# A change to a kernel

A Trainium2 kernel in raw Bass. Each change is traced through the code before it is run; then its result is given, and at the end why.

## The inputs

From the reference program:

~~~python
D_MODEL = 1024
BATCH = 1
SEQ = 256
DEPTH = 2
N_META = 16
N_A_LAYERS = DEPTH // 2
N_B_LAYERS = DEPTH - N_A_LAYERS
N_HEADS = 8
HEAD_DIM = D_MODEL // N_HEADS
N_KV_HEADS = 2
GROUP = N_HEADS // N_KV_HEADS
ROPE_THETA = 500000.0
IDX_HEADS = 4
IDX_DIM = 64
INDEX_TOPK = 256
Q_BLOCK = 128
PEER_HEADS = 8
PEER_QUERY_DIM = 256
PEER_HALF = PEER_QUERY_DIM // 2
N_KEYS = 128
N_EXPERTS = N_KEYS * N_KEYS
PEER_TOPK = 16
PEER_CHUNK = 128
RMS_EPS = 1e-6
A_Q = N_HEADS * HEAD_DIM
A_K = N_KV_HEADS * HEAD_DIM
A_V = N_KV_HEADS * HEAD_DIM
A_QI = IDX_HEADS * IDX_DIM
A_KI = IDX_DIM
A_WI = IDX_HEADS
A_COLS = A_Q + A_K + A_V + A_QI + A_KI + A_WI
A_SPLITS = [A_Q, A_Q + A_K, A_Q + A_K + A_V, A_Q + A_K + A_V + A_QI, A_Q + A_K + A_V + A_QI + A_KI]
kernel_name = "yoco_dsa_stickbreak_peer_meta"
_drawn_inputs = setup_inputs
def setup_inputs(seed: int = 0) -> dict:
    key = jax.random.key(seed)
    ks = jax.random.split(key, 20)
    f32 = jnp.float32
    hd = N_HEADS * HEAD_DIM
    def nrm(k, shape, scale):
        return jax.random.normal(k, shape, f32) * scale
    def gain(k, shape):
        return 1.0 + 0.02 * jax.random.normal(k, shape, f32)
    return {
        "x": nrm(ks[0], (BATCH, SEQ, D_MODEL), 1.0),
        "meta_tokens": nrm(ks[1], (N_META, D_MODEL), 1.0),
        "a_norm": gain(ks[2], (N_A_LAYERS, D_MODEL)),
        "a_w_in": nrm(ks[3], (N_A_LAYERS, D_MODEL, A_COLS), D_MODEL ** -0.5),
        "a_q_norm": gain(ks[4], (N_A_LAYERS, HEAD_DIM)),
        "a_k_norm": gain(ks[5], (N_A_LAYERS, HEAD_DIM)),
        "a_w_o": nrm(ks[6], (N_A_LAYERS, hd, D_MODEL), hd ** -0.5),
        "kv_norm": gain(ks[7], (D_MODEL,)),
        "kv_w": nrm(ks[8], (D_MODEL, 2 * N_KV_HEADS * HEAD_DIM), D_MODEL ** -0.5),
        "b_norm": gain(ks[9], (N_B_LAYERS, D_MODEL)),
        "b_w_q": nrm(ks[10], (N_B_LAYERS, D_MODEL, hd), D_MODEL ** -0.5),
        "b_w_o": nrm(ks[11], (N_B_LAYERS, hd, D_MODEL), hd ** -0.5),
        "ffn_norm": gain(ks[12], (DEPTH, D_MODEL)),
        "peer_w_q": nrm(ks[13], (DEPTH, D_MODEL, PEER_HEADS * PEER_QUERY_DIM), D_MODEL ** -0.5),
        "peer_subkeys": nrm(ks[14], (DEPTH, 2, N_KEYS, PEER_HALF), PEER_HALF ** -0.5),
        "peer_u": nrm(ks[15], (DEPTH, N_EXPERTS, D_MODEL), D_MODEL ** -0.5),
        "peer_v": nrm(ks[16], (DEPTH, N_EXPERTS, D_MODEL), 0.1),
    }
def setup_inputs(seed=0):
    import zlib
    import numpy as np
    out = dict(_drawn_inputs(seed))
    spreads = {}
    factors = {'a_q_norm': 8.0, 'a_k_norm': 8.0, 'kv_norm': 4.544, 'b_norm': 8.0, 'ffn_norm': 5.525}
    for name, (base, spread) in spreads.items():
        noise = np.random.default_rng([zlib.crc32(name.encode()), seed]).standard_normal(out[name].shape)
        drawn = base * np.exp(spread * noise) if base else spread * noise
        out[name] = __import__('jax').numpy.asarray(drawn.astype(out[name].dtype))
    for name, factor in factors.items():
        out[name] = (out[name] * factor).astype(out[name].dtype)
    return out
~~~

## The kernel

This version passes the check below. Parts that the changes do not touch are left out, as marked.

~~~python
from contextlib import ExitStack
import concourse.bass as bass
from concourse import mybir
F32 = mybir.dt.float32
U32 = mybir.dt.uint32
ALU = mybir.AluOpType
ACT = mybir.ActivationFunctionType
AX = mybir.AxisListType
P = 128
D = 1024
KC = D // P
META = 16
TILES = 3
NT = [META, P, P]
OFF = [0, META, META + P]
T = META + 2 * P
KEYS = [META, META + P, T]
HEADS = 8
KV = 2
GROUP = HEADS // KV
IDX_HEADS = 4
TOPK = 64
Q_COLS = HEADS * 128
A_COLS = 1860
EXPERTS = 16384
NKEYS = 128
SEL = 16
GT = 16
SCALE = 128.0 ** -0.5
IDX_SCALE = 1.0 / 16.0
EPS = 1e-6
NEG = -1.0e30
MASKED = -3.0e38
TAKEN = -3.4e38
TAKEN_BELOW = -3.2e38
WB = 6
RING = 8
LAG = 13
TAIL = (9, 11, 13, 15)
XC = META + P
class Chain:
    def __init__(self, eng, sem):
        self.eng, self.sem, self.n = eng, sem, 0
    def mark(self, ins):
        self.n += 1
        ins.then_inc(self.sem, 1)
    def need(self):
        self.eng.wait_ge(self.sem, self.n)
    def do(self, ins):
        self.mark(ins)
        self.need()
def build(nc, x, meta, a_norm, a_w_in, a_q_norm, a_k_norm, a_w_o, kv_norm, kv_w, b_norm, b_w_q, b_w_o,
# ... lines 53 to 55 left out
    with ExitStack() as ctx:
        def sb(name, cols, dt=F32, rows=P):
            return ctx.enter_context(nc.sbuf_tensor(name, [rows, cols], dt))
        def sem(name):
            return ctx.enter_context(nc.semaphore(name))
        bank = ctx.enter_context(nc.psum_tensor("banks", [P, 8, 512], F32))
# ... lines 62 to 75 left out
        QT = qt_t[:, :].rearrange("p (s m n) -> p s m n", s=2, n=XC)
        qm_t = sb("meta_queries_T", 2 * P)
        QM = qm_t[:, :].rearrange("p (c m) -> p c m", c=2)
# ... lines 79 to 81 left out
        XR = xr_t[:, :].rearrange("p (i d) -> p i d", d=D)
        dg_t = sb("diagonals", 16 * P)
        DG = dg_t[:, :].rearrange("p (k m) -> p k m", m=P)
        l_t = sb("logits", GROUP * T)
        L = l_t[:, :].rearrange("p (h k) -> p h k", k=T)
# ... lines 87 to 89 left out
        SC, WK = e_t[:, 0:T], e_t[:, T:2 * T]
# ... lines 91 to 95 left out
        PT = pt_t[:, :].rearrange("p (j m) -> p j m", m=512)
        TMP = pt_t[:, 0:1280]
# ... lines 98 to 100 left out
        PJ = {1: s_t[:, 0:1920], 0: xr_t[:, 0:1920], 2: re_t[:, 256:2176]}
        PJ = {(i, part): a for i, a in PJ.items() for part in ("x", "k", "qa", "qb")}
        PJ[0, "q"], PJ[2, "q"], PJ[2, "k"] = xr_t[:, 0:Q_COLS], xr_t[:, 2 * D:2 * D + Q_COLS], s_t[:, D:D + 1280]
        PJ = {k: a.rearrange("p (b d) -> p b d", d=P) for k, a in PJ.items()}
        JUNK, JUNKQ, TMPX = DG[:, 0:8, :], DG[:, 8:16, :], dg_t[:, D:D + 160]
        XH = sb("x_norm", D)
        grow = sb("ffn_gain_row", D)
        V_t = sb("values", TILES * 256)
        V = V_t[:, :].rearrange("p (i d) -> p i d", d=256)
# ... lines 110 to 115 left out
        WI = WI_t[:, :].rearrange("p (i h) -> p i h", i=TILES)
        BIAS = sb("bias", T)
        BIAS0 = sb("bias_T0", META)
        LATER = sb("later", T + 1)
        rope_t = sb("rope", TILES * 48)
        RO = rope_t[:, :].rearrange("p (i c) -> p i c", c=48)
# ... lines 122 to 131 left out
        XS = sb("select_tokens", P)
        XSEL = sb("tokens_of_rows", META)
        S1 = sb("scores_left", 2 * P)
        top = sb("top_values", 32)
        top_i = sb("top_index", 32, U32)
        top_f = sb("top_index_f", 32)
        cand = sb("candidates", 256)
        cand2 = S1
        best = sb("best", SEL)
        pick = sb("pick", SEL, U32)
        pick_a = sb("pick_a", 2 * SEL, U32)
        pick_f = sb("pick_f", 2 * SEL)
        OH = sb("one_hot", 2 * 256)
        id_f = sb("id_f", 3 * SEL)
        IDS = [sb(f"ids{p}", SEL, U32) for p in range(4)]
        nb0 = sb("minus_best", 1)
        GE = sb("gate_exp", SEL)
        GS = sb("gate_sum", 2)
        GA = [sb(f"gates{p}", SEL) for p in range(4)]
        DOT = [sb(f"dots{p}", SEL) for p in range(2)]
        GL = sb("gelu", SEL)
        AV = [sb(f"activations{p}", SEL) for p in range(2)]
        SSQ = sb("sum_squares", 11)
        MS = sb("mean_squares", 11)
        RT = sb("roots", 11)
        RS = sb("rstd", 11)
# ... lines 158 to 172 left out
        s_ev = sem("s_ev")
# ... lines 174 to 222 left out
        s_gexp = sem("s_gexp")
        s_ids = sem("s_ids")
        s_dots = sem("s_dots")
        s_gelu = sem("s_gelu")
        s_act = sem("s_act")
# ... lines 228 to 233 left out
        NORM = {("a", 1): 0, ("a", 0): 1, ("a", 2): 2, ("f0", 1): 3, ("f0", 0): 4, ("f0", 2): 5,
                ("b", 0): 6, ("b", 1): 7, ("f1", 1): 8, ("b", 2): 9, ("f1", 2): 10}
        XTC = [2, 4, 6, 8, 10, 12, 14, 18, 20, 24, 26]
        GAIN = {"a": 0, "kv": 1, "b": 2, "f0": 3, "f1": 4}
        PARTS = {p: n + 1 for n, p in enumerate(((1, "x"), (0, "x"), (0, "k"), (1, "k"), (1, "qa"), (1, "qb"),
                                                 (2, "x"), (2, "k"), (2, "q"), (0, "q")))}
        EVICTED = {p: n + 1 for n, p in enumerate(((1, "x"), (0, "x"), (1, "qa"), (1, "qb"), (2, "x"), (2, "q"), (0, "q")))}
        COPIED = {0: 1, 1: 2, 2: 3}
        NORMED = {p: n + 1 for n, p in enumerate(((0, "k"), (1, "k"), (1, "qa"), (1, "qb"), (2, "k"), (2, "q"), (0, "q")))}
        INDEXED = {1: 1, 0: 2, 2: 3}
        TURNED = {p: n + 1 for n, p in enumerate(("x", "k", (1, "qa"), (1, "qb"), (2, "x"), (2, "k"), (2, "q"), (0, "q")))}
        WITH_Q = {(1, "qa"): 1, (1, "qb"): 2, (2, "q"): 3, (0, "q"): 4}
        KEPT = {"x": 1, "k": 2, (2, "x"): 3, (2, "k"): 4}
        ATT = {(0, 1): 0, (0, 0): 1, (0, 2): 2, (1, 1): 3, (1, 2): 4}
        STEPS = {(0, 1): 0, (0, 2): 24, (1, 1): 48, (1, 2): 84}
        WO_FIRST = (0, 1, 4, 5, 2, 3, 6, 7)
        STREAM = [("a_wo", m) for m in WO_FIRST] + [("pq0", m) for m in range(16)] + \
# ... lines 251 to 253 left out
        EVENTS = {}
        for _l, _i in ((0, 1), (0, 2), (1, 1), (1, 2)):
            for _k, _m in ((("pq", 4),) if _l == 0 else (("kv", 2), ("bq", 2), ("pq", 4))):
                for _q in range(_m):
                    EVENTS[_l, _i, _k, _q] = len(EVENTS)
        SCORES = {}
        for _l, _i, _n in ((0, 1, 4), (0, 2, 4), (0, 0, 1), (1, 1, 4), (1, 2, 4)):
            for _q in range(_n):
                SCORES[_l, _i, _q] = len(SCORES)
        WO_CHUNK = {(0, 1): 0, (0, 2): 2, (1, 1): 4, (1, 2): 6}
        PBANK = {(1, "x"): 3, (0, "x"): 7, (0, "k"): 6, (1, "k"): 2, (1, "qa"): 0, (1, "qb"): 1, (2, "x"): 7, (2, "k"): 7,
                 (2, "q"): 6, (0, "q"): 6}
        PCOLS = {"x": (1536, A_COLS), "k": (1024, 1536), "qa": (0, 512), "qb": (512, 1024)}
        def turn_bank(l, i, g, j):
            return 2 - 2 * g + j if (l, i) == (0, 1) else (0, 4, 5)[j]
        def pv_bank(l, i, g):
            return 4 if (l, i) == (0, 1) else 3
        def logit_banks(l, i, g):
            n, keys = NT[i], KEYS[i]
            if (l, i) == (0, 1):
                return bank[:n, 2 - 2 * g:4 - 2 * g, :].rearrange("p b (t k) -> p (b t) k", k=256)[:, :, :keys]
            return bank[:n, 0:4, :keys]
        def weights_at(l, i, g):
            return XH[:, :].rearrange("p (j m) -> p j m", m=512) if (l, i, g) == (0, 1, 1) else PT
        def logits_at(l, i, g):
            return R4 if (l, i, g) == (0, 1, 1) else L
        PTD = {(0, 1): 0, (0, 2): 2, (1, 1): 4, (1, 2): 6}
        FIN = {(0, 1): 1, (0, 0): 2, (0, 2): 3, (1, 1): 4, (1, 2): 5}
        HEAD_RANGE = {"q": (0, 8), "qa": (0, 4), "qb": (4, 8), "k": (8, 10)}
        def first_block(l, i, kind):
            at = {"wo": 0, "pq": 8} if l == 0 else {"kv": 0, "bq": 4, "wo": 12, "pq": 20}
            return STEPS[l, i] + at[kind]
        GROUPS = ([(0, 1, j) for j in range(8)] + [(0, 0, 0)] + [(0, 2, j) for j in range(8)] +
                  [(1, 1, j) for j in range(8)] + [(1, 2, j) for j in range(8)])
        NG = len(GROUPS)
        ROUTE_STEPS = 9
        ROUTE_AT = {}
        for _m in range(1, NG):
            for _p in range(ROUTE_STEPS):
                _at = (15 if _m == 2 else max(16 * (_m - 1) - 3, 0)) + _p
                ROUTE_AT.setdefault(divmod(_at, 16), []).append((_m, _p))
        ENDS = {7: (0, 1), 8: (0, 0), 16: (0, 2), 24: (1, 1), 32: (1, 2)}
        X_BANKS = ((110, 127, (0, 1), (0, 0, 0)), (131, 143, (0, 0), None), (147, 189, (0, 2), None),
                   (263, 271, (0, 2), (1, 1, 3)), (275, 317, (1, 1), None),
                   (391, 399, (1, 1), (1, 2, 3)), (403, 527, (1, 2), None))
        XP = bank[:, 0:2, :].rearrange("p b n -> p (b n)")
        X_ROWS = {(0, 1): 1, (0, 0): 2, (0, 2): 3, (1, 1): 4, (1, 2): 5}
        def half_work(l, i, g, slots):
            return [(k, name, l, i, g) for k, name in zip(slots, ("logits", "soft_a", "soft_b", "turn", "turned", "pv"))] + \
                ([(slots[2] + 1, "soft_c", l, i, g), (slots[2] + 2, "soft_d", l, i, g)] if l else [])
        def norm_work(k, kind, i):
            return [(k, "norm", kind, i), (k + 1, "xhT", kind, i), (k + 2, "xT", kind, i)]
        def blocks_work(name, what, blocks, slots):
            return [(k, name, *what, m) for m, k in zip(blocks, slots, strict=True)]
        def attention_a():
            wo, pq = ("wo", (0, 2)), ("pq", (0, 2))
            return ([(2, "pj", 2, "q"), (9, "pj", 0, "q")] +
                    [(k, "pick", 2, range(r, r + 1)) for k, r in zip((9, 10, 11, 12), range(4, 8))] +
                    blocks_work("pq", (0, 1), range(4, 8), (10, 11, 12, 13)) + [(14, "scores", 0, 1, 1)] +
                    [(15, "qk_a", 2, "q"), (15, "qk", 2, "q"), (17, "qk_b", 2, "q"), (18, "qkT", 2, "q"), (18, "qk_out", 2, "q"),
                     (17, "qk_a", 0, "q"), (17, "qk", 0, "q"), (19, "qk_b", 0, "q"), (20, "qkT", 0, "q"), (20, "qk_out", 0, "q")] +
                    blocks_work("pq", (0, 1), range(8, 12), (15, 17, 19, 21)) + [(23, "scores", 0, 1, 2)] +
                    half_work(0, 0, 0, (24, 24, 24, 25, 25, 26)) + half_work(0, 0, 1, (27, 27, 27, 28, 28, 29)) +
                    blocks_work("pq", (0, 1), range(12, 16), (24, 26, 28, 29)) + [(30, "scores", 0, 1, 3)] +
                    half_work(0, 2, 0, (31, 31, 33, 35, 37, 38)) + half_work(0, 2, 1, (40, 40, 42, 44, 46, 47)) +
                    blocks_work(*wo, range(0, 4), (48, 51, 53, 56)) + [(58, "res", 0, 2, 0)] +
                    blocks_work(*wo, range(4, 8), (59, 61, 64, 67)) + [(69, "res", 0, 2, 1)] +
                    norm_work(70, "f0", 0) + [(71, "xrow0"), (72, "xrow", 0, 0)] +
                    norm_work(72, "f0", 2) + [(74, "xrow", 0, 2)] +
                    blocks_work(*pq, range(16), (75, 77, 79, 81, 83, 84, 86, 88, 90, 92, 94, 96, 98, 100, 102, 104)) +
                    [(84, "scores", 0, 2, 0), (91, "scores", 0, 2, 1), (98, "scores", 0, 2, 2), (106, "scores", 0, 2, 3),
                     (106, "scores", 0, 0, 0)])
        def attention_b(i):
            wo, pq = ("wo", (1, i)), ("pq", (1, i))
            return ((norm_work(18, "b", 0) if i == 1 else []) + norm_work(20 if i == 1 else 19, "b", i) +
                    blocks_work("kv", (i,), range(0, 4), (24, 26, 28, 30)) +
                    blocks_work("bq", (i,), range(0, 8), (32, 33, 35, 37, 39, 41, 43, 45)) +
                    half_work(1, i, 0, (47, 47, 51, 55, 57, 58)) + half_work(1, i, 1, (60, 60, 64, 68, 70, 71)) +
                    blocks_work(*wo, range(0, 4), (72, 74, 76, 78)) + [(80, "res", 1, i, 0)] +
                    blocks_work(*wo, range(4, 8), (80, 82, 84, 86)) + [(88, "res", 1, i, 1)] +
                    norm_work(89, "f1", i) + [(91, "xrow", 1, i)] +
                    blocks_work(*pq, range(16), (92, 94, 95, 97, 98, 100, 101, 103, 104, 106, 107, 109, 110, 112, 113, 115)) +
                    [(99, "scores", 1, i, 0), (105, "scores", 1, i, 1), (111, "scores", 1, i, 2), (117, "scores", 1, i, 3)])
        work = {}
        for first, steps in ((0, attention_a()), (9, attention_b(1)), (17, attention_b(2))):
            for slot, *what in steps:
                work.setdefault(GROUPS[first + slot // 16], []).append((slot % 16, *what))
        def gaps(steps, n, slot):
            for k, name, *what in work.get(GROUPS[n], ()):
                if k == slot and name in steps:
                    steps[name](*what)
# ... lines 345 to 349 left out
            def w_in(k, part):
                a, z = PCOLS[part]
                for hf in range(2):
                    c = slice(4 * hf, 4 * hf + 4)
                    w = w_q[:, c, a:z] if a < Q_COLS else w_r[:, c, a - Q_COLS:z - Q_COLS]
                    sp.dma_start(w, w_rows[:, c, a:z]).then_inc(s_win[2 * k + hf], 16)
# ... lines 356 to 414 left out
            def gather(table, ids, k, slot):
                pool.indirect_dma_start(
                    out=ring[:, slot, :], out_offset=None, in_=table,
                    in_offset=bass.IndirectOffsetOnAxis(ap=ids[:, k:k + 1], axis=0)).then_inc(s_ld[slot], 16)
            def u_rows_of(n, k):
                if k == 0:
                    pool.wait_ge(s_ids, n + 1)
                    if n == 0:
                        pool.wait_ge(s_proj, PARTS[2, "k"])
                if 16 * n + k >= RING:
                    pool.wait_ge(s_dots, 16 * n + k + 1 - RING)
                gather(u_rows, IDS[n % 4], k, k % RING)
            def v_rows_of(n, k):
                if n == 0 and k < RING:
                    if k < RING - 1:
                        pool.wait_ge(s_wqu, k + 1)
                    else:
                        pool.wait_ge(s_proj, PARTS[0, "q"])
                if 16 * n + k >= RING:
                    pool.wait_ge(s_vused, 16 * n + k + 1 - RING)
                gather(v_rows, IDS[n % 4], k, RING + k % RING)
# ... lines 436 to 441 left out
        def _(act):
            c = Chain(act, s_actc)
            A = act.activation
            def norm(kind, i):
                k, n = NORM[kind, i], NT[i]
                if k:
                    act.wait_ge(s_xhT, 2 * k)
                if k > 3:
                    act.wait_ge(s_xr, (1, 2, 3, 3, 3, 4, 4)[k - 4])
                if kind == "a":
                    act.wait_ge(s_x[i], 16)
                elif kind == "b":
                    act.wait_ge(s_fin, FIN[0, i])
                else:
                    act.wait_ge(s_res, WO_CHUNK[0 if kind == "f0" else 1, i or 2] + 2)
                A(XH[:n, :], hx[:n, i, :], ACT.Square, accum_out=SSQ[:n, k:k + 1]).then_inc(s_ssq, 1)
                act.wait_ge(s_ms, k + 1)
                A(RT[:n, k:k + 1], MS[:n, k:k + 1], ACT.Sqrt).then_inc(s_root, 1)
                act.wait_ge(s_rstd, k + 1)
                A(XH[:n, :], hx[:n, i, :], ACT.Copy, scale=RS[:n, k:k + 1]).then_inc(s_xh, 1)
# ... lines 462 to 484 left out
            def qk(i, part):
                n, h0, h1 = NT[i], *HEAD_RANGE[part]
                act.wait_ge(s_hms, NORMED[i, part])
                own = hs0 if (i, part) == (0, "q") else hs
                A(own[:n, 20 + h0:20 + h1], own[:n, h0:h1], ACT.Sqrt).then_inc(s_hroot, 1)
            def qk_out(i, part):
                n, (h0, h1) = NT[i], HEAD_RANGE[part]
                act.wait_ge(s_qkT, TURNED[i, part])
                if part in ("qa", "qb"):
                    src = bank[:, 4 if part == "qa" else 5, :].rearrange("p (h n) -> p h n", n=n)
                else:
                    src = bank[:, 0:2, :].rearrange("p b (h n) -> p (b h) n", n=n) if n == P else \
                        bank[:, 0, :8 * n].rearrange("p (h n) -> p h n", n=n)
                A(qT[i][:, h0:h1, :], src, ACT.Copy).then_inc(s_qk, 1)
            def select(i):
                n, keys = NT[i], KEYS[i]
                act.wait_ge(s_idx, i)
                if i == 1:
                    src = bank[:n, 0:2, :].rearrange("p b (t k) -> p t b k", k=256)[:, :, :, :keys]
                    A(R4[:n, :, :keys].rearrange("p (t b) k -> p t b k", b=2), src, ACT.Relu, scale=IDX_SCALE).then_inc(s_relu, 1)
                else:
                    A(R4[:n, 0:3, :keys], bank[:n, 0:3, :keys], ACT.Relu, scale=IDX_SCALE)
                    A(R4[:n, 3, :keys], bank[:n, 6, :keys], ACT.Relu, scale=IDX_SCALE).then_inc(s_relu, 1)
            def soft(l, i, g):
                n, keys, t = NT[i], KEYS[i], ATT[l, i]
                u = 2 * t + g
                act.wait_ge(s_e1, u + 1)
                if l == 0:
                    z = logits_at(l, i, g)[:n, :, :keys]
                    A(z, z, ACT.Exp).then_inc(s_e2, 1)
                else:
                    c.do(A(E4[:n, :, :keys], E4[:n, :, :keys], ACT.Exp, scale=-1.0))
                    A(E4[:n, :, :keys], E4[:n, :, :keys], ACT.Ln, bias=1.0).then_inc(s_e2, 1)
            def soft_d(l, i, g):
                n, keys, u = NT[i], KEYS[i], 2 * ATT[l, i] + g
                act.wait_ge(s_e3, u - 6 + 1)
                A(L[:n, :, :keys], L[:n, :, :keys], ACT.Exp).then_inc(s_probb, 1)
            def turned(l, i, g):
                n, u = NT[i], 2 * ATT[l, i] + g
                act.wait_ge(s_PTp, u + 1)
                A(weights_at(l, i, g)[:n, i, :GROUP * n], bank[:n, turn_bank(l, i, g, i), :GROUP * n], ACT.Copy).then_inc(s_PT, 1)
                if (l, i, g) == (0, 1, 0):
                    A(weights_at(l, i, g)[:META, 0, :GROUP * n], bank[:META, turn_bank(l, i, g, 0), :GROUP * n], ACT.Copy).then_inc(s_PTd, 1)
            def pv(l, i, g):
                n, u = NT[i], 2 * ATT[l, i] + g
                act.wait_ge(s_pv, u + 1)
                A(oT[i][:, GROUP * g:GROUP * (g + 1), :],
                  bank[:, pv_bank(l, i, g), :GROUP * n].rearrange("p (h n) -> p h n", n=n), ACT.Copy).then_inc(s_oT, 1)
            def pq(l, i, m):
                if m % 4 < 3:
                    return
                q, e, se = m // 4, EVENTS[l, i, "pq", m // 4], SCORES[l, i, m // 4]
                w = XC if (l, i) == (0, 2) else P
                b = 2 + 2 * (e % 2)
                act.wait_ge(s_wbu, first_block(l, i, "pq") + m + 1)
                if se:
                    act.wait_ge(s_s, se - 1)
                if (l, i, q) == (0, 1, 0):
                    A(QT[:, 0, 2:4, 0:P], bank[:, b + 1, 0:2 * P].rearrange("p (m n) -> p m n", n=P), ACT.Copy).then_inc(s_ev, 1)
                    return
                src = bank[:, b:b + 2, 0:2 * w].rearrange("p b (m n) -> p b m n", n=w)
                if w == XC:
                    A(QM[:, :, :].rearrange("p c (h t) -> p h c t", t=META)[:, 2 * q:2 * q + 2], src[:, :, :, 0:META], ACT.Copy)
                A(QT[:, q % 2, :, 0:w].rearrange("p (b m) n -> p b m n", b=2), src, ACT.Copy).then_inc(s_ev, 1)
            def scores(l, i, q):
                se = SCORES[l, i, q]
# ... lines 551 to 564 left out
            def first_head():
                act.wait_ge(s_wbu, first_block(0, 1, "pq") + 2)
                A(QT[:, 0, 0:2, 0:P], bank[:, 2, 0:2 * P].rearrange("p (m n) -> p m n", n=P), ACT.Copy).then_inc(s_h0, 1)
                act.wait_ge(s_h0s, 1)
                act.wait_ge(s_rstd, NORM["f0", 1] + 1)
                A(S0[:, 0, :], bank[:, 1, 0:2 * P], ACT.Copy, scale=RS[:, NORM["f0", 1]:NORM["f0", 1] + 1]).then_inc(s_h0S, 1)
            def kv(i, m):
                if m < 3:
                    return
                e = EVENTS[1, i, "kv", 0]
                act.wait_ge(s_wbu, first_block(1, i, "kv") + 4)
                a, w = (0, META + P) if i == 1 else (META + P, P)
                A(kT[:, :, a:a + w], bank[:, 2:4, :w], ACT.Copy).then_inc(s_ev, 1)
                if i == 1:
                    A(V[:META, 0, :], bank[:META, 5, 0:256], ACT.Copy)
                A(V[:, i, :], bank[:, 4, 0:256], ACT.Copy).then_inc(s_ev, 1)
            def bq(i, m):
                if m % 4 < 3:
                    return
                e = EVENTS[1, i, "bq", m // 4]
                act.wait_ge(s_wbu, first_block(1, i, "bq") + m + 1)
                A(qT[i][:, m - 3:m + 1, :], bank[:, 2 + 2 * (e % 2), :].rearrange("p (h n) -> p h n", n=P), ACT.Copy).then_inc(s_ev, 1)
            gap = {"norm": norm, "qk": qk, "qk_out": qk_out, "soft_a": soft, "soft_d": soft_d, "turned": turned,
                   "pv": pv, "pq": pq, "scores": scores, "kv": kv, "bq": bq, "pj": project}
            act.wait_ge(s_ones, 1)
            A(GE[:, 0:1], ones[:, 0:1], ACT.Sqrt)
            norm("a", 1)
            norm("a", 0)
# ... lines 593 to 595 left out
            qk(0, "k")
            select(1)
            qk(1, "k")
            project(1, "qa")
            qk(1, "qa")
            project(1, "qb")
            qk_out(1, "qa")
            qk(1, "qb")
            A(GE[:, 0:1], ones[:, 0:1], ACT.Exp)
            project(2, "x")
            qk_out(1, "qb")
            soft(0, 1, 0)
            turned(0, 1, 0)
            soft(0, 1, 1)
            pv(0, 1, 0)
            turned(0, 1, 1)
            pv(0, 1, 1)
            select(2)
            norm("f0", 1)
            def gate_exp(m):
                act.wait_ge(s_best, m + 1)
                A(GE[:, :], best[:, :], ACT.Exp, bias=nb0[:, :], accum_out=GS[:, 0:1]).then_inc(s_gexp, 1)
            def gelu(n, half):
                a = slice(8 * half, 8 * half + 8)
                act.wait_ge(s_dots, 16 * n + 8 * half + 8)
                if n:
                    act.wait_ge(s_act, 2 * n + half - 1)
                A(GL[:, a], DOT[n % 2][:, a], ACT.Gelu).then_inc(s_gelu, 1)
            def x_to_banks(w):
                first, _, (l, i), scores_before = X_BANKS[w]
                act.wait_ge(s_xr, X_ROWS[l, i])
                if scores_before:
                    act.wait_ge(s_S, SCORES[scores_before] + 1)
                else:
                    act.wait_ge(s_dots, X_BANKS[w - 1][1] + 1)
                A(XP, XR[:, i, :], ACT.Copy).then_inc(s_xp, 1)
            def diagonals(n, half):
                act.wait_ge(s_act, 2 * n + half + 1)
                w, own = (P, ident) if GROUPS[n][1] else (META, XSEL)
                for k in range(8 * half, 8 * half + 8):
                    if n and k % 4 == 0:
                        act.wait_ge(s_vused, 16 * (n - 1) + k + 4)
                    A(DG[:, k, :w], own[:, :], ACT.Copy, scale=AV[n % 2][:, k:k + 1]).then_inc(s_DG, 1)
            first_head()
            pq(0, 1, 3)
            project(2, "k")
            scores(0, 1, 0)
            gate_exp(0)
            qk(2, "k")
            act.wait_ge(s_const, 2)
            for n in range(NG + 1):
                if n:
                    gelu(n - 1, 1)
                if n == NG:
                    diagonals(n - 1, 1)
                    break
                for k in range(16):
                    if k == 8:
                        gelu(n, 0)
                    if k == 11:
                        diagonals(n, 0)
# ... lines 657 to 662 left out
                    for m, p in ROUTE_AT.get((n, k), ()):
                        if p == 6:
                            gate_exp(m)
        @block.vector
        def _(dve):
# ... lines 668 to 672 left out
            def inverse_root(dst, ms, root, tmp):
                c.do(dve.reciprocal(dst, root))
                c.do(tt(tmp, ms, dst, ALU.mult))
                c.do(tt(tmp, tmp, dst, ALU.mult))
                c.do(ts(tmp, tmp, -0.5, 1.5, ALU.mult, ALU.add))
                return tt(dst, dst, tmp, ALU.mult)
            def norm(kind, i):
                k, n = NORM[kind, i], NT[i]
                dve.wait_ge(s_ssq, k + 1)
                ts(MS[:n, k:k + 1], SSQ[:n, k:k + 1], 1.0 / D, EPS, ALU.mult, ALU.add).then_inc(s_ms, 1)
                dve.wait_ge(s_root, k + 1)
                inverse_root(RS[:n, k:k + 1], MS[:n, k:k + 1], RT[:n, k:k + 1], nt_[:n, 0:1]).then_inc(s_rstd, 1)
# ... lines 685 to 700 left out
            def xrow(l, i):
                n = NT[i]
                dve.wait_ge(s_grow, 16 * (l + 1))
                if i == 0:
                    dve.wait_ge(s_xr0, 1)
                    tt(XR[:, 0, :], bank[:, 0:2, :].rearrange("p b n -> p (b n)"), grow[:, :], ALU.mult).then_inc(s_xr, 1)
                    return
                dve.wait_ge(s_xh, NORM[("f0", "f1")[l], i] + 1)
                tt(XR[:, i, :], XH[:, :], grow[:, :], ALU.mult).then_inc(s_xr, 1)
            def rotate(view, i, hd, at, heads, tmp=TMP):
                n = NT[i]
# ... lines 712 to 722 left out
            def project(i):
                n, b = NT[i], PBANK[i, "k"]
                dve.wait_ge(s_proj, PARTS[i, "k"])
                dve.tensor_copy(PJ[i, "k"][:n, 8:10, :], bank[:n, b, 0:256].rearrange("p (b d) -> p b d", d=P))
                dve.tensor_copy(V[:n, i, :], bank[:n, b, 256:512]).then_inc(s_pjd, 1)
            def index(i):
                n, pj, a = NT[i], PJ[i, "x"], 0 if i else 4
                dve.wait_ge(s_pj, EVICTED[i, "x"])
                heads = pj[:n, 12:15, :].rearrange("p b (t d) -> p (b t) d", d=64)
                c.do(rotate(heads[:, a:5, :], i, 8, 32, 5 - a, TMPX))
                dve.tensor_copy(pj[:n, 14, 64:128], pj[:n, 14, 0:64]).then_inc(s_ix, 1)
            def qk(i, part, half=0):
# ... lines 735 to 744 left out
                if half == 1:
                    ts(ms, ms, 1.0 / P, EPS, ALU.mult, ALU.add).then_inc(s_hms, 1)
                    return
                if p > 1:
# ... lines 749 to 755 left out
                if half == 0:
                    ts(ms, ms, 1.0 / P, EPS, ALU.mult, ALU.add).then_inc(s_hms, 1)
                dve.wait_ge(s_hroot, p)
                c.do(inverse_root(rs, ms, rt, tmp))
# ... lines 760 to 763 left out
            def qk_a(i, part):
                qk(i, part, 1)
            def qk_b(i, part):
                qk(i, part, 2)
            def index_out(i):
                dve.wait_ge(s_qkT, TURNED["x" if i == 1 else (2, "x")])
                b = 2 if i == 1 else 6
                dve.tensor_copy(qiT[i][:, :, :], bank[:, b, 0:256].rearrange("p (h n) -> p h n", n=P))
                if i == 1:
                    dve.tensor_copy(kiT[:, 0:META], bank[:, b, 384:400])
                dve.tensor_copy(kiT[:, OFF[i]:OFF[i] + P], bank[:, b, 256:384]).then_inc(s_qkd, 1)
            def k_out(i):
                dve.wait_ge(s_qkT, TURNED["k" if i == 1 else (2, "k")])
                b = 3 if i == 1 else 0
                if i == 1:
                    dve.tensor_copy(kT[:, :, 0:META], bank[:, b, 256:288].rearrange("p (h n) -> p h n", n=META))
                dve.tensor_copy(kT[:, :, OFF[i]:OFF[i] + P], bank[:, b, 0:256].rearrange("p (h n) -> p h n", n=P)).then_inc(s_qkd, 1)
            def later(i, strict):
                a = P + META - OFF[i] + strict
                return LATER[:NT[i], a:a + KEYS[i]]
# ... lines 784 to 798 left out
            def turned(l, i, g):
                n, u = NT[i], 2 * ATT[l, i] + g
                if i:
                    dve.wait_ge(s_PTp, u + 1)
                    for j in range(i):
                        kn = NT[j]
                        ins = dve.tensor_copy(weights_at(l, i, g)[:kn, j, :GROUP * n], bank[:kn, turn_bank(l, i, g, j), :GROUP * n])
                    ins.then_inc(s_PTd, 1)
            def soft_a(l, i, g):
# ... lines 808 to 811 left out
                if l == 0:
# ... lines 813 to 816 left out
                    c.do(dve.reduce_max(red[:n, r:r + 4], z, AX.X))
                    tt(z, z, red[:n, r:r + 4].unsqueeze(2).broadcast_to([n, GROUP, keys]), ALU.subtract).then_inc(s_e1, 1)
                else:
                    ts(z, logit_banks(l, i, g), SCALE, None, ALU.mult).then_inc(s_zread, 1)
                    dve.wait_ge(s_zread, u + 1)
                    stt(E4[:n, :, :keys], z, -1.0, z, ALU.mult, ALU.max).then_inc(s_e1, 1)
            def soft_b(l, i, g):
# ... lines 824 to 827 left out
                if l == 0:
                    c.do(dve.reduce_sum(red[:n, r + 4:r + 8], z, AX.X))
                    c.do(dve.reciprocal(red[:n, r + 8:r + 12], red[:n, r + 4:r + 8]))
                    tt(z, z, red[:n, r + 8:r + 12].unsqueeze(2).broadcast_to([n, GROUP, keys]), ALU.mult).then_inc(s_prob, 1)
                    return
                e = E4[:n, :, :keys]
# ... lines 834 to 836 left out
            def soft_c(l, i, g):
                n, keys = NT[i], KEYS[i]
                c.need()
                for h in range(GROUP):
                    ins = dve.tensor_tensor_scan(C4[:n, h, 0:keys][:, ::-1], ones[:n, :].broadcast_to([n, keys]),
                                                 E4[:n, h, 0:keys][:, ::-1], 0.0, ALU.mult, ALU.add)
                c.mark(ins)
            def soft_d(l, i, g):
                n, keys = NT[i], KEYS[i]
                z, cs = logits_at(l, i, g)[:n, :, :keys], C4[:n, :, :keys]
                mask = later(i, 1).unsqueeze(1).broadcast_to([n, GROUP, keys])
                c.need()
                c.do(tt(z, z, cs, ALU.subtract))
                tt(z, z, mask, ALU.min).then_inc(s_e3, 1)
            def res(l, i, m):
                q = WO_CHUNK[l, i] + m
                dve.wait_ge(s_wo, q + 1)
                d = slice(512 * m, 512 * m + 512)
                if (l, i) == (0, 2):
                    tt(hx[:META, 0, d], hx[:META, 0, d], bank[:META, 4, :], ALU.add)
                tt(hx[:, i, d], hx[:, i, d], bank[:, 3 + 2 * m, :], ALU.add).then_inc(s_res, 1)
            gap = {"norm": norm, "xT": xt, "qk_a": qk_a, "qk_b": qk_b, "pick": select, "soft_a": soft_a, "soft_b": soft_b, "soft_c": soft_c, "soft_d": soft_d,
                   "turned": turned, "res": res,
# ... lines 860 to 874 left out
            project(1)
            qk(1, "k")
            xt("a", 2)
            qk(1, "qa")
            k_out(1)
            qk(1, "qb")
            for g in range(2):
                soft_a(0, 1, g)
                soft_b(0, 1, g)
            index(2)
            turned(0, 1, 1)
            index_out(2)
            select(2, range(0, 4))
            res(0, 1, 0)
            res(0, 1, 1)
            xt("f0", 1)
            norm("f0", 1)
            xrow(0, 1)
            def route(m, p):
                l, i, j = GROUPS[m]
                s0 = S0[:, j if i else 8, :]
                if p:
                    c.need()
                if p == 0:
                    if m:
                        dve.wait_ge(s_S, SCORES[l, i, j // 2] + 1)
                    else:
                        dve.wait_ge(s_h0S, 1)
                    for h in range(2):
                        ins = dve.max(top[:, 16 * h:16 * h + 8], s0[:, P * h:P * h + P])
                    c.mark(ins)
                elif p == 1:
                    for h in range(2):
                        s, t = slice(P * h, P * h + P), slice(16 * h, 16 * h + 8)
                        dve.max_index(top_i[:, t], top[:, t], s0[:, s])
                        ins = dve.match_replace(S1[:, s], top[:, t], s0[:, s], TAKEN)
                    c.mark(ins)
                elif p == 2:
                    for h in range(2):
                        ins = dve.max(top[:, 16 * h + 8:16 * h + 16], S1[:, P * h:P * h + P])
                    c.mark(ins)
                elif p == 3:
                    for h in range(2):
                        s, t = slice(P * h, P * h + P), slice(16 * h + 8, 16 * h + 16)
                        dve.max_index(top_i[:, t], top[:, t], S1[:, s])
                    a = top[:, 0:16].unsqueeze(2).broadcast_to([P, 16, 16])
                    b = top[:, 16:32].unsqueeze(1).broadcast_to([P, 16, 16])
                    c.mark(tt(cand[:, :].rearrange("p (a b) -> p a b", b=16), a, b, ALU.add))
                elif p == 4:
                    c.do(dve.max(best[:, 0:8], cand[:, :]))
                    dve.max_index(pick[:, 0:8], best[:, 0:8], cand[:, :])
                    c.mark(dve.match_replace(cand2[:, :], best[:, 0:8], cand[:, :], TAKEN))
                elif p == 5:
                    c.do(dve.max(best[:, 8:16], cand2[:, :]))
                    dve.max_index(pick[:, 8:16], best[:, 8:16], cand2[:, :])
                    ts(nb0[:, :], best[:, 0:1], -1.0, None, ALU.mult).then_inc(s_best, 1)
                elif p == 6:
                    dve.wait_ge(s_best, m + 1)
                    ts(pick_a[:, 0:16], pick[:, :], 4, None, ALU.logical_shift_right)
                    ts(pick_a[:, 16:32], pick[:, :], 15, None, ALU.bitwise_and)
                    c.do(dve.tensor_copy(top_f[:, :], top_i[:, :]))
                    c.mark(dve.tensor_copy(pick_f[:, :], pick_a[:, :]))
                elif p == 7:
                    oh = OH[:, :].rearrange("p (k a) -> p k a", a=16)
                    c.do(tt(oh, pick_f[:, :].unsqueeze(2).broadcast_to([P, 32, 16]),
                            iota16[:, :].unsqueeze(1).broadcast_to([P, 32, 16]), ALU.is_equal))
                    for h in range(2):
                        ins = tt(oh[:, 16 * h:16 * h + 16, :], oh[:, 16 * h:16 * h + 16, :],
                                 top_f[:, 16 * h:16 * h + 16].unsqueeze(1).broadcast_to([P, 16, 16]), ALU.mult)
                    c.mark(ins)
                else:
                    c.do(dve.reduce_sum(id_f[:, 0:32], OH[:, :].rearrange("p (k a) -> p k a", a=16), AX.X))
                    c.do(stt(id_f[:, 32:48], id_f[:, 0:16], float(NKEYS), id_f[:, 16:32], ALU.mult, ALU.add))
                    if m >= 4:
                        dve.wait_ge(s_vused, 16 * (m - 3))
                    ts(IDS[m % 4][:, :], id_f[:, 32:48], float(EXPERTS * l), None, ALU.add).then_inc(s_ids, 1)
                    dve.wait_ge(s_gexp, m + 1)
                    c.do(dve.reciprocal(GS[:, 1:2], GS[:, 0:1]))
                    c.do(ts(GA[m % 4][:, :], GE[:, :], GS[:, 1:2], None, ALU.mult))
            def weigh(n, half):
                a = slice(8 * half, 8 * half + 8)
                dve.wait_ge(s_gelu, 2 * n + half + 1)
                if n >= 2:
                    dve.wait_ge(s_DG, 16 * (n - 2) + 8 * half + 8)
                tt(AV[n % 2][:, a], GL[:, a], GA[n % 4][:, a], ALU.mult).then_inc(s_act, 1)
            def fin(n):
                l, i = ENDS[n]
                dve.wait_ge(s_vused, 16 * n + 16 - (len(TAIL) if n == NG - 1 else 0))
                tt(hx[:NT[i], i, :], hx[:NT[i], i, :], bank[:NT[i], 6:8, :].rearrange("p b n -> p (b n)"), ALU.add).then_inc(s_fin, 1)
            for p in range(ROUTE_STEPS):
                route(0, p)
            qk(2, "k")
            k_out(2)
            for n in range(NG):
                for k in range(16):
                    slot, x_row = k % RING, XR[:, GROUPS[n][1], :]
                    for w, (first, last, _, _) in enumerate(X_BANKS):
                        if first == 16 * n + k:
                            dve.wait_ge(s_xp, w + 1)
                        if first <= 16 * n + k <= last:
                            x_row = XP
                    dve.wait_ge(s_ld[slot], 16 * (2 * n + k // RING + 1))
                    if 16 * n + k:
                        dve.wait_ge(s_dots, 16 * n + k)
                    stt(ring[:, slot, :], ring[:, slot, :], 1.0, x_row, ALU.mult, ALU.mult,
                        accum_out=DOT[n % 2][:, k:k + 1]).then_inc(s_dots, 1)
                    if n and k == 2:
                        weigh(n - 1, 1)
# ... lines 983 to 989 left out
            weigh(NG - 1, 1)
            dve.wait_ge(s_act, 2 * NG)
            for k in TAIL:
                slot = RING + k % RING
                dve.wait_ge(s_ld[slot], 16 * (2 * NG - 2 + k // RING + 1))
                c.do(stt(hx[:, 2, :], ring[:, slot, :], AV[(NG - 1) % 2][:, k:k + 1], hx[:, 2, :], ALU.mult, ALU.add))
            fin(NG - 1)
        @block.tensor
        def _(pe):
            mm = pe.matmul
            def put(dst, src):
                return pe.transpose(dst, src, ident[:src.shape[0], :src.shape[0]])
# ... lines 1002 to 1049 left out
            def index_t(i):
                pe.wait_ge(s_ix, INDEXED[0 if i == 1 else 2])
                b = 2 if i == 1 else 6
                if i == 2:
                    pe.wait_ge(s_pjd, COPIED[0])
                for m in range(3):
                    ins = put(bank[:, b, P * m:P * m + P], PJ[i, "x"][:, 12 + m, :])
                if i == 1:
                    ins = put(bank[:, b, 384:400], PJ[0, "x"][:META, 14, :])
                ins.then_inc(s_qkT, 1)
            def k_t(i):
                pe.wait_ge(s_roped, NORMED[i, "k"])
                b = 3 if i == 1 else 0
                pe.wait_ge(s_pj, EVICTED[i, "x"])
                if i == 2:
                    pe.wait_ge(s_S, 1)
                for m in range(2):
                    ins = put(bank[:, b, P * m:P * m + P], PJ[i, "k"][:, 8 + m, :])
                    if i == 1:
                        a = 256 + META * m
                        ins = put(bank[:, b, a:a + META], PJ[0, "k"][:META, 8 + m, :])
                ins.then_inc(s_qkT, 1)
# ... lines 1072 to 1086 left out
            def select(i):
                n, keys = NT[i], KEYS[i]
                if i == 1:
                    pe.wait_ge(s_setup, 2)
                pe.wait_ge(s_qkd, KEPT["x" if i == 1 else (2, "x")])
                for h in range(IDX_HEADS):
                    r = slice(64 * (h % 2), 64 * (h % 2) + 64)
                    dst = bank[:n, h % 2, 256 * (h // 2):256 * (h // 2) + keys] if i == 1 else bank[:n, (0, 1, 2, 6)[h], :keys]
                    ins = mm(dst, qiT[i][r, h // 2, :], kiT[r, :keys], start=True, stop=True)
                ins.then_inc(s_idx, 1)
            def logits(l, i, g):
# ... lines 1098 to 1107 left out
                if l == 1 and g == 0:
                    pe.wait_ge(s_ev, EVENTS[1, i, "bq", 1] + 1)
                    pe.wait_ge(s_S, SCORES[(0, 0, 0) if i == 1 else (1, 1, 3)] + 1)
                    pe.wait_ge(s_dots, X_BANKS[2 if i == 1 else 4][1] + 1)
# ... lines 1112 to 1114 left out
            def turn(l, i, g):
                n, u = NT[i], 2 * ATT[l, i] + g
                if l == 0:
                    pe.wait_ge(s_prob, u + 1)
                else:
                    pe.wait_ge(s_probb, u - 6 + 1)
                for j in range(i + 1):
                    for h in range(GROUP):
                        ins = put(bank[:, turn_bank(l, i, g, j), h * n:h * n + n],
                                  logits_at(l, i, g)[:n, h, OFF[j]:OFF[j] + P])
                ins.then_inc(s_PTp, 1)
            def pv(l, i, g):
                n, u = NT[i], 2 * ATT[l, i] + g
                pe.wait_ge(s_PT, u + 1)
                if i:
                    pe.wait_ge(s_PTd, PTD[l, i] + g + 1)
                for j in range(i + 1):
                    kn = NT[j]
                    ins = mm(bank[:, pv_bank(l, i, g), :GROUP * n], V[:kn, j, P * g:P * g + P], weights_at(l, i, g)[:kn, j, :GROUP * n],
                             start=j == 0, stop=j == i)
                ins.then_inc(s_pv, 1)
                if (l, i) != (0, 1):
                    pe.wait_ge(s_oT, u + 1)
            def weights(b):
                pe.wait_ge(s_wb[b % WB], 16 * (b // WB + 1))
                return wb[:, b % WB, :, :]
            def two_banks(e):
                if e >= 2:
                    pe.wait_ge(s_ev, e - 1)
                return 2 + 2 * (e % 2)
            def wo(l, i, m):
# ... lines 1146 to 1160 left out
                if m % 4 == 3:
                    pe.wait_ge(s_wbu, b + 1)
                    pe.sem_inc(s_wo, 1)
            def pq(l, i, m):
                o, w = (0, META + P) if (l, i) == (0, 2) else (META, P)
                b, e = first_block(l, i, "pq") + m, EVENTS[l, i, "pq", m // 4]
# ... lines 1167 to 1186 left out
            def scores(l, i, q):
                se = SCORES[l, i, q]
                if se:
                    pe.wait_ge(s_S, se)
                if se == 2:
                    pe.wait_ge(s_qk, WITH_Q[0, "q"])
                pe.wait_ge(s_ev, EVENTS[l, i or 2, "pq", q if i else 3] + 1)
                for k in range(2 if se == 0 else 0, 4 if i else 2):
                    qs = QM[:, k, :] if i == 0 else QT[:, q % 2, k, :][:, META:XC] if (l, i) == (0, 2) else QT[:, q % 2, k, 0:P]
                    ins = mm(bank[:, q % 2, P * k:P * k + P], qs, skT[:, 2 * l + k % 2, :], start=True, stop=True)
                ins.then_inc(s_s, 1)
            def first_scores():
                pe.wait_ge(s_h0, 1)
                for k in range(2):
                    ins = mm(bank[:, 1, P * k:P * k + P], QT[:, 0, k, 0:P], skT[:, k, :], start=True, stop=True)
                ins.then_inc(s_h0s, 1)
            def xrow0():
                pe.wait_ge(s_xh, NORM["f0", 0] + 1)
                for m in range(2):
                    ins = mm(bank[:, m, :], XS[:META, :], XH[:META, 512 * m:512 * m + 512], start=True, stop=True)
                ins.then_inc(s_xr0, 1)
# ... lines 1208 to 1224 left out
            def bq(i, m):
                b, e = first_block(1, i, "bq") + m, EVENTS[1, i, "bq", m // 4]
                to = two_banks(e) if m % 4 == 0 else 2 + 2 * (e % 2)
                ws = weights(b)
                for k in range(2):
                    cc = 2 * (m % 4) + k
                    for h in range(4):
                        ins = mm(bank[:, to, P * h:P * h + P], ws[:, k, P * h:P * h + P], xT[:, cc, META:META + P],
                                 start=cc == 0 and h == 0, stop=cc == KC - 1, skip_group_check=True)
                ins.then_inc(s_wbu, 1)
# ... lines 1235 to 1309 left out
_INS = ["x", "meta_tokens", "a_norm", "a_w_in", "a_q_norm", "a_k_norm", "a_w_o", "kv_norm", "kv_w", "b_norm",
        "b_w_q", "b_w_o", "ffn_norm", "peer_w_q", "peer_subkeys", "peer_u", "peer_v"]
def _rope_table():
    import numpy as np
    pos = np.arange(T, dtype=np.float32)
    cols = []
    for r in (32, 16):
        inv = np.float32(500000.0) ** (-np.arange(r // 2, dtype=np.float32) * np.float32(2.0) / np.float32(r))
        ang = pos[:, None] * inv[None, :].astype(np.float32)
        cols += [np.cos(ang), np.sin(ang)]
    return np.ascontiguousarray(np.concatenate(cols, axis=1).astype(np.float32))
def kernel(**inputs):
# ... lines 1322 to 1327 left out
    for name in _INS + ["rope"]:
        a = _rope_table() if name == "rope" else _np.ascontiguousarray(inputs[name])
        arrays[f"in_{name}_dram"] = a
        args.append(nc.dram_tensor(f"in_{name}_dram", a.shape, _mybir.dt.from_np(a.dtype), kind="ExternalInput").ap())
    args.append(nc.dram_tensor("out_0_dram", (1, 2 * P, D), F32, kind="ExternalOutput").ap())
# ... lines 1333 to 1336 left out
~~~

## The check

Each version is built for the chip and then run in the instruction-level simulator with its race detector on. The run must end, and the outputs must be finite and agree with the reference within bounds. A version can fail by a data race, a semaphore race, a deadlock, NaN or inf, wrong values, a read of memory that it has not written, or a refusal by the build. The simulator fills memory that was never written with NaN and refuses most reads of bytes that still belong to an earlier tile.

## Change 1, to the kernel above

~~~diff
--- before.py
+++ after.py
@@ -1,3 +1,4 @@
+from collections import namedtuple
 from contextlib import ExitStack
 import concourse.bass as bass
 from concourse import mybir
@@ -298,6 +299,14 @@
                    (391, 399, (1, 1), (1, 2, 3)), (403, 527, (1, 2), None))
         XP = bank[:, 0:2, :].rearrange("p b n -> p (b n)")
         X_ROWS = {(0, 1): 1, (0, 0): 2, (0, 2): 3, (1, 1): 4, (1, 2): 5}
+        Picks = namedtuple("Picks", "top top_f best pick_a pick_f id_f gate_exp")
+        IN_SBUF = Picks(top, top_f, best, pick_a, pick_f, id_f, GE)
+        IN_BANK = Picks(*(bank[:, 2, a:z] for a, z in ((0, 32), (32, 64), (64, 80), (80, 112), (112, 144), (144, 192), (192, 208))))
+        IN_BANK = IN_BANK._replace(pick_a=IN_BANK.pick_a.bitcast(U32))
+        GL_BANK = bank[:, 2, 208:224]
+        BANK_ROUTE, BANK_GELU = 26, 25
+        def picks(m):
+            return IN_BANK if m >= BANK_ROUTE else IN_SBUF
         def half_work(l, i, g, slots):
             return [(k, name, l, i, g) for k, name in zip(slots, ("logits", "soft_a", "soft_b", "turn", "turned", "pv"))] + \
                 ([(slots[2] + 1, "soft_c", l, i, g), (slots[2] + 2, "soft_d", l, i, g)] if l else [])
@@ -614,13 +623,14 @@
             norm("f0", 1)
             def gate_exp(m):
                 act.wait_ge(s_best, m + 1)
-                A(GE[:, :], best[:, :], ACT.Exp, bias=nb0[:, :], accum_out=GS[:, 0:1]).then_inc(s_gexp, 1)
+                A(picks(m).gate_exp[:, :], picks(m).best[:, :], ACT.Exp, bias=nb0[:, :], accum_out=GS[:, 0:1]).then_inc(s_gexp, 1)
             def gelu(n, half):
                 a = slice(8 * half, 8 * half + 8)
                 act.wait_ge(s_dots, 16 * n + 8 * half + 8)
                 if n:
                     act.wait_ge(s_act, 2 * n + half - 1)
-                A(GL[:, a], DOT[n % 2][:, a], ACT.Gelu).then_inc(s_gelu, 1)
+                to = GL_BANK if n >= BANK_GELU else GL
+                A(to[:, a], DOT[n % 2][:, a], ACT.Gelu).then_inc(s_gelu, 1)
             def x_to_banks(w):
                 first, _, (l, i), scores_before = X_BANKS[w]
                 act.wait_ge(s_xr, X_ROWS[l, i])
@@ -893,8 +903,11 @@
             def route(m, p):
                 l, i, j = GROUPS[m]
                 s0 = S0[:, j if i else 8, :]
+                top, top_f, best, pick_a, pick_f, id_f, gate = picks(m)
                 if p:
                     c.need()
+                elif m == BANK_ROUTE:
+                    dve.wait_ge(s_ev, EVENTS[1, 2, "pq", 2] + 1)
                 if p == 0:
                     if m:
                         dve.wait_ge(s_S, SCORES[l, i, j // 2] + 1)
@@ -950,13 +963,14 @@
                     ts(IDS[m % 4][:, :], id_f[:, 32:48], float(EXPERTS * l), None, ALU.add).then_inc(s_ids, 1)
                     dve.wait_ge(s_gexp, m + 1)
                     c.do(dve.reciprocal(GS[:, 1:2], GS[:, 0:1]))
-                    c.do(ts(GA[m % 4][:, :], GE[:, :], GS[:, 1:2], None, ALU.mult))
+                    c.do(ts(GA[m % 4][:, :], gate[:, :], GS[:, 1:2], None, ALU.mult))
             def weigh(n, half):
                 a = slice(8 * half, 8 * half + 8)
                 dve.wait_ge(s_gelu, 2 * n + half + 1)
                 if n >= 2:
                     dve.wait_ge(s_DG, 16 * (n - 2) + 8 * half + 8)
-                tt(AV[n % 2][:, a], GL[:, a], GA[n % 4][:, a], ALU.mult).then_inc(s_act, 1)
+                gelu = GL_BANK if n >= BANK_GELU else GL
+                tt(AV[n % 2][:, a], gelu[:, a], GA[n % 4][:, a], ALU.mult).then_inc(s_act, 1)
             def fin(n):
                 l, i = ENDS[n]
                 dve.wait_ge(s_vused, 16 * n + 16 - (len(TAIL) if n == NG - 1 else 0))
~~~

### Trace

1. The diff, hunk by hunk.
   - `namedtuple` import only.
   - `IN_BANK` places seven routing buffers in PSUM bank 2: top 0:32, top_f 32:64, best 64:80, pick_a 80:112 (as U32), pick_f 112:144, id_f 144:192, gate_exp 192:208. `GL_BANK` takes 208:224. `BANK_ROUTE` is 26 and `BANK_GELU` is 25.
   - ACT `gate_exp(m)` reads best and writes the gate exponentials in bank 2 for m >= 26.
   - ACT `gelu(n, half)` writes bank 2 for n >= 25.
   - DVE `route(m, p)` rebinds its names through `picks(m)`. At m = 26, p = 0 it also waits on `s_ev`.
   - DVE `route` p = 8 reads the gate exponentials from bank 2, and `weigh` reads `GL_BANK`.

2. Is bank 2 free of its earlier use? `GROUPS` holds 8+1+8+8+8 = 33 entries, so index 25 is (1,2,0) and 26 is (1,2,1).
   - `EVENTS` numbers (0,1) pq 0–3, (0,2) pq 4–7, and (1,1) kv 8–9, bq 10–11, pq 12–15. For (1,2) it gives kv 16–17, bq 18–19, pq 20–23.
   - With `b = 2 + 2 * (e % 2)`, event 22 is the last on banks 2–3 and event 23 uses banks 4–5.
   - The new wait is `EVENTS[1, 2, "pq", 2] + 1` = 23, which covers event 22's eviction.
   - Printed later users: scores use banks 0–1, `XP` uses 0–1, `fin` reads 6–7.
   - On these lines old PE data in bank 2 is finished with before route 26.

3. Can the new wait hang? Route 26 p = 0 sits at 16·25−3 = 397, so n = 24, k = 13. Block m = 11 of pq (1,2) has slot 109, which is group 17+6 = 23, slot 13. ACT evicts it one group earlier, so the value 23 arrives without needing route 26. No cycle appears.

4. Does `gelu(25, 0)` need its own `s_ev` wait? ACT issues it at n = 25, k = 8, after its own eviction read at n = 23, k = 13. The Trainium skill's PSUM page gives ScalarE a strict FIFO queue. The `s_dots` value of 408 additionally comes from DVE after route 26 p = 0 passed its wait on event 22. That orders it.

5. Names and first writes, route 26.
   - p0 and p2 write top. p4 and p5 write best 0:8 and 8:16. p6 writes pick_a, top_f and pick_f. p8 writes id_f 0:32, then 32:48.
   - `gate_exp(26)` writes the gate columns before p8 passes `dve.wait_ge(s_gexp, m + 1)`.
   - `gelu(25, half)` writes columns of `GL_BANK` before `weigh(25, half)` waits `s_gelu`, and both sides switch at the same n.
   - In `route` the local names are bound before use. Every moved operand is 4 bytes wide, so the PSUM write-dtype rule holds. Nothing is read unwritten.

6. Is each DVE operand set legal? `max_index(top_i, top, s0)` and `match_replace` take one input from the bank and one from SBUF. The p7 product takes oh from SBUF and top_f from the bank. Two places differ:
   - p3: `tt(cand..., a, b, ALU.add)` has a = top 0:16 and b = top 16:32, both now in bank 2.
   - p8: `stt(id_f[:, 32:48], id_f[:, 0:16], float(NKEYS), id_f[:, 16:32], ...)` reads two bank slices.

   The Trainium skill's PSUM page allows a VectorE instruction one tensor input from PSUM, and says a second is read as zeros with no error reported. On the chip the candidate sums would lose the right-hand score and the ids would lose their low part. The page names no build refusal for this case, so a refusal is possible but not established. This is a hardware-rule fault whatever form it takes.

7. Are ACT and DVE kept apart in bank 2 around `gate_exp(26)`? p5 ends with `ts(nb0...).then_inc(s_best, 1)`, giving 27. ACT waits `s_best, m + 1` = 27, then reads bank 2 columns 64:80 and writes 192:208. DVE at p6 also only waits `s_best, m + 1` = 27, then writes pick_a at 80:112, top_f at 32:64 and pick_f at 112:144. p7 reads pick_f and top_f.
   - The first DVE line that waits for ACT is `s_gexp, m + 1`, in p8 after its `reduce_sum` and `stt`.
   - So p6, p7 and the start of p8 have no order against the ACT instruction. Both engines touch bank 2 on all 128 partitions.
   - In the earlier layout these were separate SBUF buffers, where disjoint addresses sufficed.
   - The PSUM page says ScalarE and VectorE accesses to one bank and quadrant collide even on disjoint columns, reads included, and must be guarded by bank.

8. Does gelu meet the same problem? Half 0: `gelu(25, 0)` needs `s_dots` 408, after route 26 p8 at 405 (n = 25, k = 5). Route 27 starts at 413. That window holds if `weigh(25, 0)` comes before k = 13, and its call is in left-out lines.
   - Half 1: `gelu(25, 1)` waits `s_dots` 416, from the dot at n = 25, k = 15. Route 27 p2 falls on 415, the same slot, and p3, p4, p5 on 416–418.
   - The printed `weigh(n - 1, 1)` comes at k = 2 and waits for the gelu. p2 and p3 place no wait on it, so DVE uses of top can overlap ACT writes of `GL_BANK`. The exact placement inside a slot is left out, but p3 at n = 26, k = 0 precedes that weigh in any case.

9. Byte-level reuse: best for route 27 is rewritten after p8 of route 26 waited `s_gexp`. The gate columns are read by a completed `c.do` before the next `s_best`. These close. The conflict is therefore one of banks, not of bytes.

10. Semaphore values: no increment was added or removed, and the one new wait reads a counter fed by ACT's evictions in order. No semaphore race arises.

11. Weighing. The unguarded pair in step 7 is released by the same value, 27, on both engines and recurs for m = 26 to 32. Step 8 adds another pair. Of the double PSUM operands of step 6, the one in p3 comes earlier in program order; both would change values, or be refused if the builder tests them. Wrong values would surface only at the output comparison, after the race detector has met the bank conflict. The forecast is a PSUM bank conflict between ACT `gate_exp` and DVE `route` p6, with a refusal over two PSUM inputs as the main alternative.

Verdict before the run: it fails with a data race (chance of passing: 17 in 100).

### Result

The version was refused by the build.

~~~text
AssertionError: tensor_tensor: in0 and in1 cannot both be in PSUM; an instruction reads at most one non-scalar input from PSUM (copy one to SBUF first)
  line 1347, in kernel: build(nc, *args)
  line 676, in build: @block.vector
  line 1003, in _: route(m, p)
  line 935, in route: c.mark(tt(cand[:, :].rearrange("p (a b) -> p a b", b=16), a, b, ALU.add))
~~~

## Trying a fix

Step 6 found it: the refused `tensor_tensor` has `a` and `b`, both slices of `top` in bank 2, as in0 and in1; `id_f` would meet the same rule. Those two buffers return to SBUF. Waits cure the bank overlaps of steps 7 and 8.

~~~diff
--- before.py
+++ after.py
@@ -303,5 +303,5 @@
         IN_SBUF = Picks(top, top_f, best, pick_a, pick_f, id_f, GE)
         IN_BANK = Picks(*(bank[:, 2, a:z] for a, z in ((0, 32), (32, 64), (64, 80), (80, 112), (112, 144), (144, 192), (192, 208))))
-        IN_BANK = IN_BANK._replace(pick_a=IN_BANK.pick_a.bitcast(U32))
+        IN_BANK = IN_BANK._replace(top=top, id_f=id_f, pick_a=IN_BANK.pick_a.bitcast(U32))
         GL_BANK = bank[:, 2, 208:224]
         BANK_ROUTE, BANK_GELU = 26, 25
@@ -935,4 +935,6 @@
                     c.mark(tt(cand[:, :].rearrange("p (a b) -> p a b", b=16), a, b, ALU.add))
                 elif p == 4:
+                    if m > BANK_ROUTE:
+                        dve.wait_ge(s_gelu, 2 * m - 2)
                     c.do(dve.max(best[:, 0:8], cand[:, :]))
                     dve.max_index(pick[:, 0:8], best[:, 0:8], cand[:, :])
@@ -944,4 +946,6 @@
                 elif p == 6:
                     dve.wait_ge(s_best, m + 1)
+                    if m >= BANK_ROUTE:
+                        dve.wait_ge(s_gexp, m + 1)
                     ts(pick_a[:, 0:16], pick[:, :], 4, None, ALU.logical_shift_right)
                     ts(pick_a[:, 16:32], pick[:, :], 15, None, ALU.bitwise_and)
~~~

No printed DVE instruction now takes two tensor inputs from bank 2. Five routing buffers and the gelu output stay there. Route p4 waits for the earlier gelu, and p6 for its own `gate_exp`, whose producers need only earlier DVE steps, so no cycle appears. Remaining risks are a build rule on `max_index` or `match_replace` with `best` in PSUM, and left-out lines that use bank 2. A pass is likely. Chance of passing: 83 in 100.

The patched version passed the check.

The run confirms that the build accepts the patched version and that the simulated outputs pass; it was not run on a chip. The patch cures the fault. It gives up bank placement for `top` and `id_f`, the overlap of p6, p7 and the start of p8 with `gate_exp`, and that of p4 with the earlier gelu. Copying one input of p3's `tt` and one of p8's `stt` to SBUF would also meet the operand rule, but that was not run, and p2 and p3 would still have no order against that gelu. That nothing else uses bank 2 by then, and where the loop calls `route` and `weigh(n, 0)`, rests on left-out lines. No run tested the `id_f` move or either wait alone. "producers need only earlier DVE steps" holds for their own waits; ACT's queue also holds `diagonals`, which waits for `s_vused`.

## Why change 1 failed

The rule is in the Trainium skill's PSUM page, which allows a VectorE instruction at most one tensor input from PSUM; the message shows that the builder enforces it. In the passing kernel `top = sb("top_values", 32)` and `id_f = sb("id_f", 3 * SEL)` kept both inputs of the candidate sum and of the id computation in SBUF. The build stopped at the first of the two, so a refusal of the second was not run.

On a chip. The build refuses this version, so no program exists and nothing reaches a chip.

The trace in hindsight. Step 6 found the line and the rule and left the outcome open: "The page names no build refusal for this case, so a refusal is possible but not established." The false step is step 11, which put the fault behind a bank conflict. Two slices of one `bank` tensor as the two inputs break an operand rule that needs no schedule, and the check lists "a refusal by the build". An operand fault known when the code is emitted can be refused before any run, so it should have ranked first.

Step 11's "after the race detector has met the bank conflict" assumed a run that never began.

The conflict of steps 7 and 8 was never run. The patched version orders those pairs: p6 waits for its own `gate_exp`, p4 waits for the gelu of group m - 2, and p2 and p3 no longer touch bank 2. Its pass does not show whether the detector would have reported the pairs. The slot numbers 397, 405, 413, 415 and 416 and the event values recount correctly.

To carry over. When a change moves VectorE buffers into PSUM, check every two-input instruction for two PSUM tensor inputs, including two slices of one moved buffer, and rank such an operand fault ahead of any race. Pointer scalars and the inputs of the `MATCH_VALUE_LOAD` pairs do not count under the rule.
